# A change to a kernel

A Trainium2 kernel in raw Bass. Each change is traced through the code before it is run; then its result is given, and at the end why.

## The inputs

From the reference program:

~~~python
D_MODEL = 2048
BATCH = 1
SEQ = 512
DEPTH = 1
SGU_WIDTH = D_MODEL
SGU_GROUPS = 8
SGU_GROUP_DIM = SGU_WIDTH // SGU_GROUPS
SGU_CHUNK = 128
GLA_HEADS = 4
GLA_KEY_WIDTH = D_MODEL // 2
GLA_VALUE_WIDTH = D_MODEL
GLA_HEAD_K = GLA_KEY_WIDTH // GLA_HEADS
GLA_HEAD_V = GLA_VALUE_WIDTH // GLA_HEADS
GLA_GATE_RANK = 16
GLA_GATE_TEMP = 16.0
GLA_CHUNK = 64
PEER_HEADS = 8
PEER_N_KEYS = 128
PEER_N_EXPERTS = PEER_N_KEYS * PEER_N_KEYS
PEER_QUERY_DIM = 256
PEER_HALF = PEER_QUERY_DIM // 2
PEER_TOPK = 16
PEER_TOKEN_BLOCK = 64
EPS = 1e-6
IN_SPLIT_SIZES = (SGU_WIDTH, SGU_WIDTH,
                  GLA_KEY_WIDTH, GLA_KEY_WIDTH,
                  GLA_VALUE_WIDTH, GLA_VALUE_WIDTH,
                  GLA_GATE_RANK,
                  D_MODEL, D_MODEL)
IN_WIDTH = sum(IN_SPLIT_SIZES)
kernel_name = "hybrid_sgu_gla_peer_block"
_drawn_inputs = setup_inputs
def setup_inputs(seed: int = 0) -> dict:
    key = jax.random.key(seed)
    ks = jax.random.split(key, 20)
    f32 = jnp.float32
    L, D = DEPTH, D_MODEL
    def nrm(k, shape, scale):
        return jax.random.normal(k, shape, f32) * scale
    return {
        "x": jax.random.normal(ks[0], (BATCH, SEQ, D), f32),
        "g_mix": 1.0 + nrm(ks[1], (L, D), 0.02),
        "w_in": nrm(ks[2], (L, D, IN_WIDTH), D ** -0.5),
        "w_s": nrm(ks[3], (L, SGU_GROUPS, SGU_CHUNK, SGU_CHUNK), SGU_CHUNK ** -0.5),
        "b_s": 1.0 + nrm(ks[4], (L, SGU_GROUPS, SGU_CHUNK), 0.02),
        "ln_v_g": 1.0 + nrm(ks[5], (L, SGU_WIDTH), 0.02),
        "ln_v_b": nrm(ks[6], (L, SGU_WIDTH), 0.02),
        "w_alpha_up": nrm(ks[7], (L, GLA_GATE_RANK, GLA_KEY_WIDTH), GLA_GATE_RANK ** -0.5),
        "b_alpha": nrm(ks[8], (L, GLA_KEY_WIDTH), 0.02),
        "gla_norm_g": 1.0 + nrm(ks[9], (L, GLA_HEAD_V), 0.02),
        "w_branch_a": nrm(ks[10], (L, SGU_WIDTH, D), SGU_WIDTH ** -0.5),
        "w_branch_b": nrm(ks[11], (L, GLA_VALUE_WIDTH, D), GLA_VALUE_WIDTH ** -0.5),
        "w_out": nrm(ks[12], (L, D, D), D ** -0.5),
        "g_ffn": 1.0 + nrm(ks[13], (L, D), 0.02),
        "w_query": nrm(ks[14], (L, D, PEER_HEADS * PEER_QUERY_DIM), D ** -0.5),
        "sub_keys": nrm(ks[15], (L, PEER_HEADS, 2, PEER_N_KEYS, PEER_HALF), PEER_HALF ** -0.5),
        "expert_u": nrm(ks[16], (L, PEER_N_EXPERTS, D), D ** -0.5),
        "expert_v": nrm(ks[17], (L, PEER_N_EXPERTS, D), D ** -0.5),
        "g_final": 1.0 + nrm(ks[18], (D,), 0.02),
    }
def setup_inputs(seed=0):
    import zlib
    import numpy as np
    out = dict(_drawn_inputs(seed))
    spreads = {}
    factors = {'g_mix': 3.481,
     'b_s': 8.0,
     'ln_v_g': 8.0,
     'ln_v_b': 8.0,
     'b_alpha': 8.0,
     'gla_norm_g': 8.0,
     'g_ffn': 8.0,
     'w_query': 6.018,
     'sub_keys': 6.024,
     'expert_u': 6.629,
     'expert_v': 5.993,
     'g_final': 2.841}
    for name, (base, spread) in spreads.items():
        noise = np.random.default_rng([zlib.crc32(name.encode()), seed]).standard_normal(out[name].shape)
        drawn = base * np.exp(spread * noise) if base else spread * noise
        out[name] = __import__('jax').numpy.asarray(drawn.astype(out[name].dtype))
    for name, factor in factors.items():
        out[name] = (out[name] * factor).astype(out[name].dtype)
    return out
~~~

## The kernel

This version passes the check below. Parts that the changes do not touch are left out, as marked.

~~~python
from contextlib import ExitStack, contextmanager
import concourse.bass as bass
from concourse import mybir
F32 = mybir.dt.float32
F32R = mybir.dt.float32r
U32 = mybir.dt.uint32
BF16 = mybir.dt.bfloat16
ALU = mybir.AluOpType
ACT = mybir.ActivationFunctionType
AX_X = mybir.AxisListType.X
P = 128
T = 512
D = 2048
TT = T // P
KT = D // P
BW = 512
NB = D // BW
HEADS = 4
DK, DV = 256, 512
DT = DK // P
CHUNK = 64
# ... lines 22 to 25 left out
PH = 8
KEYS = 128
TOPK = 16
ETILES = 128
EG = 4
# ... lines 31 to 33 left out
WTOK = 4
STAGE_TOK = 32
DENSE_T = 3
DENSE = DENSE_T * P
SLOTS = PH * TOPK
ROW_BUFS = 4
VALUE_BUFS = 8
STAGES = DENSE // STAGE_TOK
STEPS = STAGE_TOK // WTOK
LEAD = 16
TURN = 2
FIRST_STEP = LEAD + TURN
# ... lines 46 to 51 stand in the diff
        self.base, self.k, self.total = start, 0, 0
    def next(self, by=1):
        self.k += by
# ... lines 55 to 59 left out
    unit, acc, evac, found = 0, 0, [1] * 4, {}
    for name, units, accs, reads in (
            ("v", KT, 3 * NB, (NB,) * 4), ("gates", 2 * KT, 0, (KT, KT, 0, 0)),
            ("spatial", KT, 0, (KT // 2, KT // 2, 0, 0)),
            ("alow", 1, 0, (0, 0, 1, 0)), ("attention", 12 * HEADS, 6 * HEADS, (3 * HEADS,) * 4),
            ("merge_spatial", KT, 0, (KT // 2, KT // 2, 0, 0)),
            ("merge_attention", KT, 0, (KT // 2, KT // 2, 0, 0)),
# ... lines 67 to 70 left out
        unit, acc, evac = unit + units, acc + accs, [e + r for e, r in zip(evac, reads)]
    assert unit == N_UNITS
    return found
AT = positions()
@contextmanager
def repeat(eng, n, *counts):
    with eng.Fori(0, n) as i:
        starts = [(c.base, c.k, c.total) for c, _ in counts]
        for c, per in counts:
            c.base, c.k = i * per + (c.base + c.k), 0
        yield i
        for (c, per), (_, _, total) in zip(counts, starts):
            assert c.total - total == per, (c.total - total, per)
# ... lines 84 to 90 stand in the diff
    return (DENSE_T * db + t) % 4
def program(nc, x, x_t, weights, g_mix, g_ffn, g_final, w_s_t, b_s, ln_g, ln_b, w_up, b_alpha, norm_g,
            keys_t, g_ffn_row, expert_u, expert_v, out):
    with ExitStack() as ctx:
        place = [nc.sbuf_base + 511 & ~511]
        def at(name, shape, dtype, offset):
            return nc.alloc_sbuf_tensor_at(name, shape, dtype, offset=offset)
# ... lines 98 to 101 left out
        region_x = room(64)
        x_high = at("x_high", [P, TT, KT, P], F32R, region_x)
        x_low = at("x_low", [P, TT, KT, P], F32R, region_x + 32 * 1024)
        raw = at("raw", [P, 2, D], F32, room(16))
        high = at("high", [P, 2, D], F32R, room(16))
        low = at("low", [P, 2, D], F32R, room(16))
        region_a = room(32)
        xa = at("xa", [P, TT, D], F32, region_a)
        region_b = room(32)
        xb = at("xb", [P, TT, D], F32, region_b)
# ... lines 112 to 183 left out
        listed = Region(region_c + 40 * 1024, end)
        slot_i = listed("slot_i", [P, SLOTS], U32)
# ... lines 186 to 191 stand in the diff
        masked = c("masked", [P, TT, KEYS])
        top_v = c("top_v", [P, TT, 2, TOPK])
        top_i = c("top_i", [P, TT, 2, TOPK], U32)
# ... lines 195 to 203 left out
        all_i = c("all_i", [P, TT, 2, PH, TOPK])
        all_best = c("all_best", [P, TT, PH, TOPK])
        all_pos = c("all_pos", [P, TT, PH, TOPK], U32)
# ... lines 207 to 212 stand in the diff
        expert_i = c("expert_i", [P, 2, TT, P])
        onehot16 = c("onehot16", [P, P, TOPK])
# ... lines 215 to 217 left out
        gate_high = c("gate_high", [P, DENSE], F32R)
        gate_low = c("gate_low", [P, DENSE])
# ... lines 220 to 224 left out
        fetched = [at(f"fetched{n}", [P, D], F32, where) for n, where in enumerate((
            region_x + 24 * 1024, region_x + 56 * 1024, region_c + 24 * 1024, region_c + 32 * 1024,
            region_x, region_x + 8 * 1024, region_x + 16 * 1024, region_x + 40 * 1024))]
        gffn_all = at("gffn_all", [P, D], F32, region_x + 56 * 1024)
# ... lines 229 to 234 left out
        bank = [ctx.enter_context(nc.psum_tensor(f"bank{b}", [P, BW], F32)) for b in range(2)]
        twin = ctx.enter_context(nc.psum_tensor("twin", [P, 2 * BW], F32))
        bank += [twin[:, b * BW:(b + 1) * BW] for b in range(2)]
# ... lines 238 to 243 stand in the diff
            return ctx.enter_context(nc.semaphore(name))
# ... lines 245 to 251 left out
        evac = [sem(f"evac{b}") for b in range(4)]
# ... lines 253 to 273 left out
        dve_step = sem("dve_step")
# ... lines 275 to 311 left out
        slots_done = sem("slots_done")
        slots_turned = sem("slots_turned")
# ... lines 314 to 319 stand in the diff
        rows_done = sem("rows_done")
# ... lines 321 to 339 left out
        def _(sp):
# ... lines 341 to 355 left out
            for n, t in enumerate((DENSE_T, *range(DENSE_T))):
                for half in range(NB // 2):
                    cols = slice((NB // 2 + half) * BW, (NB // 2 + half + 1) * BW)
                    sp.wait_ge(normed, TT * NB + n * (NB // 2) + half + 1)
                    sp.dma_start(out[t * P:(t + 1) * P, cols], xb[:, t, cols]).then_inc(out_done, 16)
        @block.gpsimd
        def _(pool):
            step = Count()
            def then(ins):
                ins.then_inc(pool_step, 1)
                pool.wait_ge(pool_step, step.next())
# ... lines 367 to 379 left out
            def low_part(slot):
                pool.wait_ge(high_done, unit.next())
                nc.gpsimd.tensor_tensor(low[:, slot, :], raw[:, slot, :], high[:, slot, :].bitcast(F32),
                                        ALU.subtract).then_inc(low_done, 1)
            unit.next()
            for piece in range(4):
                cols = slice(piece * BW, (piece + 1) * BW)
# ... lines 387 to 390 left out
                nc.gpsimd.tensor_tensor(low[:, 0, cols], raw[:, 0, cols], high[:, 0, cols].bitcast(F32),
                                        ALU.subtract).then_inc(first_low if piece < 3 else low_done, 1)
# ... lines 393 to 405 left out
            nc.gpsimd.tensor_tensor(halves[1][:, :, RANK:2 * RANK], halves[0][:, :, 0:RANK],
                                    halves[1][:, :, 0:RANK].bitcast(F32), ALU.subtract).then_inc(low_done, 1)
# ... lines 408 to 410 left out
            def fetch_row(table, slot, b):
# ... lines 412 to 427 stand in the diff
            fetched_u, fetched_v = 0, 0
            for n in range(ETILES):
                low_part((n + 1) % 2)
# ... lines 431 to 441 stand in the diff
                while fetched_v < wanted:
# ... lines 443 to 446 left out
        def _(act):
# ... lines 448 to 451 left out
            def then(ins):
                ins.then_inc(act_step, 1)
                act.wait_ge(act_step, step.next())
            def high_part(first=False):
# ... lines 456 to 460 left out
                nc.scalar.activation(high[:, slot, :], raw[:, slot, :], ACT.Copy).then_inc(high_done, 1)
                slot ^= 1
            def units(n):
                return [(unit, n), (slot_in[0], 8 * n), (slot_in[1], 8 * n)]
# ... lines 465 to 469 left out
            def high_of(k, tiles):
                nc.scalar.activation(x_high[:, :, k, :], tiles, ACT.Copy).then_inc(xh_done, 1)
            def load_sqrt():
                nc.scalar.activation(norm_root[:, 0:1], ident[:, 0:1], ACT.Sqrt)
            def root(n, t, part, sums, squares_before):
                act.wait_ge(ms_done, sums)
                act.wait_ge(sq_done, squares_before + t + 1)
                nc.scalar.activation(norm_root[:, t:t + 1], squares[:, part, t:t + 1], ACT.Sqrt,
                                     bias=norm_ms[:, t:t + 1], scale=1.0 / D).then_inc(root_done, 1)
            def square_sum(t, part, start, stop):
                nc.scalar.activation(xb[:, t, start:stop], xa[:, t, start:stop], ACT.Square,
                                     accum_out=squares[:, part, t:t + 1]).then_inc(sq_done, 1)
# ... lines 482 to 484 left out
            def first_high_part(piece):
                cols = slice(piece * BW, (piece + 1) * BW)
# ... lines 487 to 777 left out
            done, scans, used = Count(AT["query"]["unit"]), Count(), Count()
            def query_head(first):
                for p in range(2):
                    act.wait_ge(unit_done, done.next())
                    nc.scalar.activation(q_t[:, p, :], bank[p][:], ACT.Copy).then_inc(evac[p], 1)
                    high_part()
                for p in range(2):
                    act.wait_ge(scored, scans.next())
# ... lines 786 to 794 stand in the diff
            stored = [Count(), Count()]
            steps = Count()
            made = Count()
            def expert_unit(j, index, first=False):
                high_part()
# ... lines 800 to 808 stand in the diff
            def experts(n):
                return [*units(n), (done, n), (read[0], n // 2), (read[1], n // 2), (stored[0], 8 * n),
# ... lines 811 to 818 left out
            def pairs(n, index):
                with repeat(act, n, *experts(2)) as i:
                    for j in range(2):
                        expert_unit(j, index + (i * 2 + j))
# ... lines 823 to 832 stand in the diff
            ins.then_inc(slots_kept, 1)
            pairs(TURN // 2, LEAD)
            kept_stages = [Count(), Count()]
            def keep_stage(s, half, n):
                if n == 0:
                    act.wait_ge(step_out, steps.next(STEPS))
                kept_stages[half].next(16)
                firsts = slice(n * P // PIECES, (n + 1) * P // PIECES)
                groups = slice(n * P // PIECES // EG, (n + 1) * P // PIECES // EG)
                at_stage = retrieved_dram[groups, :, s, :] if isinstance(s, int) else retrieved_dram[
                    groups, :, bass.ds(s, 1), :].rearrange("g j a n -> g j (a n)")
# ... lines 844 to 852 stand in the diff
                    if after or q < STEPS - 1:
                        gate_parts((q + 1) % 2, s * STAGE_TOK + (q + 1) * WTOK)
            def load_pair(group, slot):
                one = act_dram[group * EG:(group + 1) * EG] if isinstance(group, int) else act_dram[
                    bass.ds(group * EG, EG)]
                act.dma_start(act_in[:, slot, :, :], one.rearrange("e p t -> p e t")).then_inc(pair_in[slot], 16)
                one = retrieved_dram[group] if isinstance(group, int) else retrieved_dram[
                    bass.ds(group, 1)].rearrange("a j s n -> (a j) s n")
                act.dma_start(gates_in[:, slot, :, :, :].rearrange("j s e t -> j s (e t)"), one).then_inc(
                    pair_in[slot], 16)
            products, lows = Count(), Count()
            def product_high(slot):
# ... lines 865 to 877 stand in the diff
                    keep_stage(STAGES - 1, 1, n)
                if n == TRAIL - 6:
                    for half in range(2):
                        act.wait_ge(stage_out[half], kept_stages[half].now())
                    load_pair(0, 0)
                if n == TRAIL - 5:
                    load_pair(1, 1)
# ... lines 885 to 890 stand in the diff
                    product_high(slot ^ 1)
# ... lines 892 to 899 left out
            act.wait_ge(al_done, lows.next())
# ... lines 901 to 907 stand in the diff
            product_high(1)
# ... lines 909 to 920 left out
            def last_squares(t, part, start, stop):
                nc.scalar.activation(junk[t][:, start:stop], xa[:, t, start:stop], ACT.Square,
                                     accum_out=squares[:, part, t:t + 1]).then_inc(sq_done, 1)
            def last_root(n, t):
                act.wait_ge(ms_done, 3 + n)
                act.wait_ge(sq_done, 2 * TT + (2 if n == 0 else 2 + DENSE_T + n))
                nc.scalar.activation(norm_root[:, t:t + 1], squares[:, 1, t:t + 1], ACT.Sqrt,
                                     bias=norm_ms[:, t:t + 1], scale=1.0 / D).then_inc(root_done, 1)
            def scale_first(n, t):
                act.wait_ge(inv_done, n + 1)
                for db in range(NB // 2):
                    where = xb[:, t, db * BW:(db + 1) * BW]
                    nc.scalar.activation(where, where, ACT.Copy, scale=norm_inv[:, t:t + 1]).then_inc(scaled, 1)
            def store_first(n, t):
                for db in range(NB // 2):
                    act.wait_ge(scaled, n * (NB // 2) + db + 1)
                    cols = slice(db * BW, (db + 1) * BW)
                    act.dma_start(out[t * P:(t + 1) * P, cols], xb[:, t, cols]).then_inc(out_done, 16)
# ... lines 939 to 964 left out
        def _(dve):
            step = Count()
            turns, xh = Count(), Count()
            def then(ins):
                ins.then_inc(dve_step, 1)
                dve.wait_ge(dve_step, step.next())
# ... lines 971 to 973 left out
            def scaled_blocks(t, *blocks):
                for b in blocks:
                    cols = slice(b * BW, (b + 1) * BW)
# ... lines 977 to 1197 left out
            def residual(nb, t):
# ... lines 1199 to 1202 left out
                where = xa[:, t, some(nb * BW, BW)]
                nc.vector.tensor_tensor(where, bank[t][:], where, ALU.add).then_inc(evac[t], 1)
# ... lines 1205 to 1208 left out
            nc.vector.tensor_scalar(norm_ms[:], squares[:, 0, :], 1.0 / D, EPS, ALU.mult, ALU.add).then_inc(ms_done, 1)
# ... lines 1210 to 1217 left out
            scans = Count()
            def take_wait():
                nc.vector.memset(wait_at[:], 0.0)
            def top16(values, masked_values, out_v, out_i, last_sem=None):
# ... lines 1222 to 1233 left out
                then(ins)
                take_wait()
                for t in range(TT):
                    ins = nc.vector.max_index(out_i(t)[:, 8:16], out_v(t)[:, 8:16], masked_values(t))
                return ins
            with repeat(dve, PH, (scans, 2), (step, 13)) as h:
                for p in range(2):
                    dve.wait_ge(scores_done, scans.next())
                    then(top16(lambda t: scores[:, p, t * P:(t + 1) * P], lambda t: masked[:, t, :],
                               lambda t: top_v[:, t, p, :], lambda t: top_i[:, t, p, :]))
# ... lines 1244 to 1257 left out
            best_v = all_best[:].rearrange("p t h k -> p (t h) k")
            nc.vector.tensor_copy(peer_sum[:, 0, :], best_v[:, :, 0])
            then(nc.vector.tensor_copy(peer_sum[:, 1, :], best_v[:, :, 0]))
            nc.vector.tensor_tensor(best_v, best_v,
                                    peer_sum[:, 0, :].unsqueeze(2).to_broadcast([P, TT * PH, TOPK]),
                                    ALU.subtract).then_inc(peer_diff, 1)
            pos_v = all_pos[:].rearrange("p t h k -> p t (h k)")
            nc.vector.tensor_single_scalar(pos_half[:, 0, :, :], pos_v, 4, ALU.logical_shift_right)
            then(nc.vector.tensor_single_scalar(pos_half[:, 1, :, :], pos_v, TOPK - 1, ALU.bitwise_and))
            then(nc.vector.tensor_copy(pos_f[:], pos_half[:]))
# ... lines 1268 to 1278 left out
            then(nc.vector.tensor_reduce(peer_sum[:, 0, :], best_v, AX_X, ALU.add))
            then(nc.vector.reciprocal(peer_sum[:, 1, :], peer_sum[:, 0, :]))
# ... lines 1281 to 1288 stand in the diff
            then(nc.vector.scalar_tensor_tensor(out=slot_i[:], in0=expert_i[:, 0, DENSE_T, :], scalar=float(KEYS),
                                                in1=expert_i[:, 1, DENSE_T, :], op0=ALU.mult, op1=ALU.add))
# ... lines 1291 to 1303 left out
            def gate_sum(step):
                s, token = step // STEPS, step % STEPS * WTOK
                half = s % 2
                dve.wait_ge(step_mm, step + 1)
                if token == 0 and s >= 2:
                    dve.wait_ge(stage_out[half], 16 * PIECES * (s // 2))
                nc.vector.tensor_reduce(stage[half][:, :, token:token + WTOK].rearrange("p i t -> p t i"), parts, AX_X,
# ... lines 1311 to 1341 stand in the diff
                    dot(dots)
# ... lines 1343 to 1349 stand in the diff
                dve.wait_ge(pair_in[slot], pairs[slot].next(32))
                acts = act_in[:, slot, :, :].rearrange("p e (s t) -> p e s t", t=STAGE_TOK)
                nc.vector.tensor_tensor(acts, acts, gates_in[:, slot, :, :, :].rearrange("p s e t -> p e s t"),
                                        ALU.mult).then_inc(product_done, 1)
            def product_low(slot):
                dve.wait_ge(ah_done, highs.next())
                nc.vector.tensor_tensor(a_low[slot][:], act_in[:, slot, :, :], a_high[slot][:].bitcast(F32),
                                        ALU.subtract).then_inc(al_done, 1)
            start = AT["values"]
            done, acc = Count(start["unit"]), Count(start["acc"])
            sums = 0
            def first_sum(n, t):
                dve.wait_ge(sq_done, 2 * TT + (1 if n == 0 else 2 + n))
                nc.vector.tensor_scalar(norm_ms[:, t:t + 1], squares[:, 0, t:t + 1], 1.0 / D, EPS, ALU.mult,
                                        ALU.add).then_inc(ms_done, 1)
            def gained(t, db):
                cols = slice(db * BW, (db + 1) * BW)
                nc.vector.tensor_tensor(xb[:, t, cols], xa[:, t, cols], gfin[:, cols], ALU.mult)
            def last_scale(n, t):
# ... lines 1369 to 1371 left out
                for db in range(NB // 2, NB):
                    cols = slice(db * BW, (db + 1) * BW)
                    nc.vector.scalar_tensor_tensor(out=xb[:, t, cols], in0=xa[:, t, cols], scalar=norm_inv[:, t:t + 1],
                                                   in1=gfin[:, cols], op0=ALU.mult, op1=ALU.mult).then_inc(normed, 1)
            product(0)
            product_low(0)
            for n in range(ETILES):
                slot, db = n // EG % 2, n % EG
                for t in range(DENSE_T):
                    if t < DENSE_T - 1:
                        dve.wait_ge(acc_done, acc.next())
# ... lines 1383 to 1388 stand in the diff
                        first_sum(t + 1, t)
                        last_scale(t + 1, t)
                    if n // EG < ETILES // EG - 1 and (db, t) == (0, 1):
# ... lines 1392 to 1394 left out
                if n == 1:
                    dve.wait_ge(slot_act_done, 1)
                    then(nc.vector.tensor_tensor(slot_w[:], slot_act[:], slot_gate[:], ALU.mult))
                while sums < sums_by(n + 1):
# ... lines 1399 to 1405 stand in the diff
                    dve.wait_ge(gfin_in, 16)
                    first_sum(0, DENSE_T)
                    for part in range(NB // 2):
                        gained(DENSE_T, part)
                if ETILES - NB <= n < ETILES - NB // 2:
                    for t in range(DENSE_T):
                        place, b = DENSE_T * db + t, value_bank(db, t)
                        dve.wait_ge(evac[b], AT["end"]["evac"][b] - DENSE_T + place // 4 + 1)
# ... lines 1414 to 1417 left out
        def _(pe):
            unit, slot = Count(), 0
            free = [Count() for _ in range(4)]
# ... lines 1421 to 1427 stand in the diff
                for k in range(KT):
# ... lines 1429 to 1439 stand in the diff
                slot ^= 1
            def block_unit(kg, refill=None, pause=lambda n: None):
# ... lines 1442 to 1629 left out
            column(0, tile_waits=2)
# ... lines 1631 to 1647 left out
            scans = Count()
            def query_head(h, first):
                if first:
                    turned_column(0, 5 * KT, normed_before=0)
                else:
                    column(0)
                column(1)
                if first:
                    pe.wait_ge(keys_in, 16)
                for p in range(2):
                    pe.wait_ge(evac[p], free[p].now(1))
                    if not first:
                        pe.wait_ge(scores_done, scans.next())
                    for t in range(TT):
                        k = skeys[:, p, :] if first else skeys[:, bass.ds(h * 2 + p, 1), :].rearrange(
                            "p a k -> p (a k)")
                        ins = nc.tensor.matmul(bank[4 + p][:, t * P:(t + 1) * P], q_t[:, p, t * P:(t + 1) * P], k,
                                               start=True, stop=True)
                    ins.then_inc(scored, 1)
# ... lines 1667 to 1675 stand in the diff
                             (6, all_best[:].rearrange("p t h k -> p t (h k)"))):
                for t in range(DENSE_T):
# ... lines 1678 to 1684 stand in the diff
                if not first:
                    pe.wait_ge(step_out, outs.next())
                for token in range(WTOK):
                    ins = nc.tensor.matmul(twin[:, token * 2 * P:(token + 1) * 2 * P], hit2[which][:, token, :],
# ... lines 1689 to 1704 stand in the diff
                    pe.wait_ge(al_done, lows.next())
                    for db in range(NB):
                        weights_ready()
                        for t in range(DENSE_T):
# ... lines 1709 to 1718 left out
                            ins.then_inc(acc_done if t < DENSE_T - 1 else unit_done, 1)
# ... lines 1720 to 1722 left out
def kernel(**inputs):
# ... lines 1724 to 1733 left out
    at = 0
# ... lines 1735 to 1774 left out
    ins = {name: nc.dram_tensor(name, value.shape, mybir.dt.from_np(value.dtype), kind="ExternalInput").ap()
           for name, value in arrays.items()}
# ... lines 1777 to 1780 left out
~~~

## The check

Each version is built for the chip and then run in the instruction-level simulator with its race detector on. The run must end, and the outputs must be finite and agree with the reference within bounds. A version can fail by a data race, a semaphore race, a deadlock, NaN or inf, wrong values, a read of memory that it has not written, or a refusal by the build. The simulator fills memory that was never written with NaN and refuses most reads of bytes that still belong to an earlier tile.

## Change 1, to the kernel above

~~~diff
--- before.py
+++ after.py
@@ -46,6 +46,12 @@
 TRAIL = ETILES - FIRST_STEP - STEPS * STAGES
 PIECES = 4
 N_CONST = 7
+EXTRA = 32
+COLS = DENSE - EXTRA
+EXTRA_SLOTS = P // EXTRA
+EXTRA_ROWS = SLOTS // EXTRA_SLOTS
+U_ROWS = SLOTS + EXTRA_ROWS
+EXTRA_GAP = 2
 N_UNITS = 1 + KT + 2 * KT + KT + HEADS * (2 * 2 + 4 + 4) + 4 * KT + ETILES + ETILES
 class Count:
     def __init__(self, start=0):
@@ -84,7 +90,20 @@
     for (c, per), (base, k, total) in zip(counts, starts):
         c.base, c.k, c.total = base + (k + n * per), 0, total + n * per
 def dots_by(unit):
-    return min(SLOTS, max(0, unit - FIRST_STEP) * SLOTS // (ETILES - FIRST_STEP - 4))
+    return min(U_ROWS, max(0, unit - FIRST_STEP) * U_ROWS // (ETILES - FIRST_STEP - 4))
+def row_order():
+    order, slots, extras = [], 0, 0
+    for n in range(U_ROWS):
+        if extras < EXTRA_ROWS and slots == 10 + EXTRA_GAP * extras:
+            order.append((True, extras))
+            extras += 1
+        else:
+            order.append((False, slots))
+            slots += 1
+    return order
+ROW_ORDER = row_order()
+LAST_EXTRA = ROW_ORDER.index((True, EXTRA_ROWS - 1)) + 1
+assert LAST_EXTRA <= dots_by(FIRST_STEP + 76)
 def sums_by(unit):
     return min(SLOTS, max(0, unit - 4) * SLOTS // (ETILES - 14))
 def value_bank(db, t):
@@ -186,6 +205,15 @@
         slot_gate = listed("slot_gate", [P, SLOTS])
         slot_act = listed("slot_act", [P, SLOTS])
         slot_w = listed("slot_w", [P, SLOTS])
+        extra_i = listed("extra_i", [P, EXTRA_ROWS], U32)
+        extra_gate = listed("extra_gate", [P, EXTRA_ROWS])
+        extra_act = listed("extra_act", [P, EXTRA_ROWS])
+        extra_turned = listed("extra_turned", [P, 32])
+        extra_w = extra_turned
+        extra_weights = listed("extra_weights", [P, 32])
+        x_pack = at("x_pack", [P, KT, DENSE], F32R, region_a)
+        low_pack = at("low_pack", [P, KT, DENSE], F32R, region_x)
+        wide_extra = at("wide_extra", [P, D], F32, region_a + 24 * 1024)
         c = Region(region_c, region_c + 40 * 1024)
         q_t = c("q_t", [P, 2, T])
         scores = c("scores", [P, 2, T])
@@ -207,6 +235,8 @@
         act_out = at("act_out", [P, 2, DENSE], F32, skeys_at)
         c = Region(region_b, region_b + 24 * 1024)
         pos_half = c("pos_half", [P, 2, TT, P], U32)
+        extra_slots = at("extra_slots", [P, SLOTS], U32, region_b + 24 * 1024)
+        extra_gates = at("extra_gates", [P, SLOTS], F32, region_b + 25 * 1024)
         picked = at("picked", [P, P, TOPK], F32, region_b)
         c.at = region_b + 8 * 1024
         pos_f = c("pos_f", [P, 2, TT, P])
@@ -238,6 +268,10 @@
         wide = ctx.enter_context(nc.psum_tensor("wide", [P, 4 * BW], F32))
         bank += [wide[:, b * BW:(b + 1) * BW] for b in range(4)]
         gates_dram = nc.dram_tensor("gates_dram", (2 * KT, P, T), F32).ap()
+        xa_dram = nc.dram_tensor("xa_dram", (TT, P, D), F32).ap()
+        extra_x_dram = nc.dram_tensor("extra_x_dram", (EXTRA_SLOTS, EXTRA, D), F32).ap()
+        extra_i_dram = nc.dram_tensor("extra_i_dram", (EXTRA_SLOTS, EXTRA, EXTRA_ROWS), U32).ap()
+        extra_gate_dram = nc.dram_tensor("extra_gate_dram", (EXTRA_SLOTS, EXTRA, EXTRA_ROWS), F32).ap()
         act_dram = nc.dram_tensor("act_dram", (ETILES, P, DENSE), F32).ap()
         retrieved_dram = nc.dram_tensor("retrieved_dram", (ETILES // EG, P, STAGES, EG * STAGE_TOK), F32).ap()
         def sem(name):
@@ -314,6 +348,20 @@
         slots_kept = sem("slots_kept")
         gffn_in = sem("gffn_in")
         listed_done = sem("listed_done")
+        xa_saved = sem("xa_saved")
+        xa_back = [sem(f"xa_back{db}") for db in range(NB)]
+        x_packed = sem("x_packed")
+        ones_made = sem("ones_made")
+        extra_x_saved = sem("extra_x_saved")
+        extra_x_in = sem("extra_x_in")
+        extra_named = sem("extra_named")
+        extra_saved = sem("extra_saved")
+        extra_in = sem("extra_in")
+        extra_acted = sem("extra_acted")
+        extra_weighted = sem("extra_weighted")
+        extra_w_saved = sem("extra_w_saved")
+        extra_w_in = sem("extra_w_in")
+        extra_rounded = sem("extra_rounded")
         rows_in = [sem(f"rows_in{b}") for b in range(VALUE_BUFS)]
         rows_used = sem("rows_used")
         slot_act_done = sem("slot_act_done")
@@ -412,16 +460,24 @@
                 nc.gpsimd.indirect_dma_start(
                     fetched[b][:], None, table,
                     bass.IndirectOffsetOnAxis(slot_i[:, slot:slot + 1], 0)).then_inc(rows_in[b], 16)
-            def fetch_u(slot):
-                if slot >= ROW_BUFS:
-                    pool.wait_ge(rows_used, slot - ROW_BUFS + 1)
-                fetch_row(expert_u, slot, slot % ROW_BUFS)
+            def fetch_u(n):
+                extra, which = ROW_ORDER[n]
+                if n >= ROW_BUFS:
+                    pool.wait_ge(rows_used, n - ROW_BUFS + 1)
+                if extra:
+                    if which == 0:
+                        pool.wait_ge(extra_in, 2 * 16)
+                    nc.gpsimd.indirect_dma_start(
+                        fetched[n % ROW_BUFS][:], None, expert_u,
+                        bass.IndirectOffsetOnAxis(extra_i[:, which:which + 1], 0)).then_inc(rows_in[n % ROW_BUFS], 16)
+                else:
+                    fetch_row(expert_u, which, n % ROW_BUFS)
             def fetch_v(slot):
                 b = slot % VALUE_BUFS
                 if slot >= VALUE_BUFS:
-                    pool.wait_ge(rows_used, SLOTS + slot - VALUE_BUFS + 1)
+                    pool.wait_ge(rows_used, U_ROWS + slot - VALUE_BUFS + 1)
                 elif b < ROW_BUFS:
-                    pool.wait_ge(rows_used, SLOTS - ROW_BUFS + b + 1)
+                    pool.wait_ge(rows_used, U_ROWS - ROW_BUFS + b + 1)
                 else:
                     pool.wait_ge(unit_done, AT["values"]["unit"])
                 fetch_row(expert_v, slot, b)
@@ -431,11 +487,11 @@
                 if n == LEAD + 1:
                     pool.wait_ge(listed_done, 1)
                 if n > LEAD:
-                    wanted = min(SLOTS, dots_by(n) + ROW_BUFS - 1, fetched_u + (1 if n < LEAD + 4 else 2))
+                    wanted = min(U_ROWS, dots_by(n) + ROW_BUFS - 1, fetched_u + (1 if n < LEAD + 4 else 2))
                     while fetched_u < wanted:
                         fetch_u(fetched_u)
                         fetched_u += 1
-            assert fetched_u == SLOTS
+            assert fetched_u == U_ROWS and U_ROWS % ROW_BUFS == 0
             for n in range(ETILES):
                 low_part((n + 1) % 2)
                 wanted = min(SLOTS, sums_by(n) + VALUE_BUFS // 2, fetched_v + 2)
@@ -786,9 +842,21 @@
                     if not first:
                         act.wait_ge(topped, used.next())
                     nc.scalar.activation(scores[:, p, :], bank[4 + p][:], ACT.Copy).then_inc(scores_done, 1)
+            def pack(tile, source, *ks):
+                for k in ks:
+                    nc.scalar.activation(tile[:, k, :].rearrange("p (t c) -> p t c", c=P),
+                                         source[:, 0:DENSE_T, k, :].bitcast(F32), ACT.Copy).then_inc(x_packed, 1)
             query_head(True)
-            with repeat(act, PH - 1, *units(2), (done, 2), (scans, 2), (used, 2)):
+            for t in range(TT):
+                act.dma_start(xa_dram[t], xa[:, t, :]).then_inc(xa_saved, 16)
+            rows_of = xb[P - EXTRA:P, DENSE_T - 1, :].unsqueeze(1).to_broadcast([EXTRA, EXTRA_SLOTS, D])
+            act.dma_start(extra_x_dram.rearrange("j i d -> i j d"), rows_of).then_inc(extra_x_saved, 16)
+            with repeat(act, PH - 5, *units(2), (done, 2), (scans, 2), (used, 2)):
                 query_head(False)
+            act.wait_ge(xa_saved, 16 * TT)
+            for g in range(4):
+                query_head(False)
+                pack(x_pack, x_high, *range(4 * g, 4 * g + 4))
             start = AT["experts"]
             done = Count(start["unit"])
             read = [Count(start["evac"][j]) for j in range(2)]
@@ -800,9 +868,11 @@
                 act.wait_ge(unit_done, done.next())
                 if not first:
                     act.wait_ge(act_stored[j], stored[j].now())
-                nc.scalar.activation(act_out[:, j, :], bank[j][:, 0:DENSE], ACT.Gelu).then_inc(evac[j], 1)
+                nc.scalar.activation(act_out[:, j, 0:COLS], bank[j][:, 0:COLS], ACT.Gelu).then_inc(evac[j], 1)
                 act.wait_ge(evac[j], read[j].next())
                 stored[j].next(16)
+                if first:
+                    act.wait_ge(ones_made, 1)
                 dst = act_dram[index] if isinstance(index, int) else act_dram[
                     bass.ds(index, 1)].rearrange("a p n -> (a p) n")
                 act.dma_start(dst, act_out[:, j, :]).then_inc(act_stored[j], 16)
@@ -823,10 +893,18 @@
             for j in range(2):
                 expert_unit(j, j, True)
             act.dma_start(gffn_all[:], g_ffn_row.partition_broadcast(P)).then_inc(gffn_in, 16)
-            pairs(2, 2)
+            act.wait_ge(extra_x_saved, 16)
+            act.dma_start(wide_extra[:], extra_x_dram.rearrange("j i d -> (j i) d")).then_inc(extra_x_in, 16)
+            for n in range(4):
+                expert_unit(n % 2, 2 + n)
+                pack(low_pack, x_low, *range(4 * n, 4 * n + 4))
             act.wait_ge(peer_diff, 1)
             nc.scalar.activation(all_best[:], all_best[:], ACT.Exp).then_inc(peer_exp, 1)
             pairs((LEAD - 6) // 2, 6)
+            act.wait_ge(extra_named, 1)
+            for dram, tile in ((extra_i_dram, extra_slots), (extra_gate_dram, extra_gates)):
+                act.dma_start(dram.rearrange("j i g -> i j g"),
+                              tile[P - EXTRA:P, :].rearrange("p (j g) -> p j g", j=EXTRA_SLOTS)).then_inc(extra_saved, 16)
             act.wait_ge(slots_turned, 1)
             for src, dst in ((4, idx1_t), (5, idx2_t), (6, gate_high)):
                 ins = nc.scalar.activation(dst[:], bank[src][:, 0:DENSE], ACT.Copy)
@@ -844,9 +922,11 @@
                 act.dma_start(at_stage.rearrange("g j n -> j g n"),
                               stage[half][:, firsts, :].rearrange("j (g e) t -> j g (e t)", e=EG)).then_inc(
                     stage_out[half], 16)
-            def stage_units(s, half, before=True, after=True):
+            def stage_units(s, half, before=True, after=True, between={}):
                 index = s * STEPS + FIRST_STEP
                 for q in range(STEPS):
+                    if q in between:
+                        between[q]()
                     expert_unit(q % 2, index + q)
                     if before and q % 2 == 0:
                         keep_stage(s - 1, 1 - half, q // 2)
@@ -865,13 +945,22 @@
                 act.wait_ge(product_done, products.next())
                 nc.scalar.activation(a_high[slot][:], act_in[:, slot, :, :], ACT.Copy).then_inc(ah_done, 1)
             gate_parts(0, 0)
+            act.wait_ge(extra_saved, 16 * 2)
+            for dram, tile in ((extra_i_dram, extra_i), (extra_gate_dram, extra_gate)):
+                act.dma_start(tile[:], dram.rearrange("j i g -> (j i) g")).then_inc(extra_in, 16)
             stage_units(0, 0, before=False)
             stage_units(1, 1)
             with repeat(act, STAGES // 2 - 2, *experts(2 * STEPS), (steps, 2 * STEPS), (made, 2 * STEPS),
                         *[(kept_stages[half], 16 * PIECES) for half in range(2)]) as i:
                 stage_units(i * 2 + 2, 0)
                 stage_units(i * 2 + 3, 1)
-            stage_units(STAGES - 2, 0)
+            def extra_acts():
+                act.wait_ge(rows_used, LAST_EXTRA)
+                nc.scalar.activation(extra_act[:], extra_act[:], ACT.Gelu).then_inc(extra_acted, 1)
+            def extra_rounds():
+                act.wait_ge(extra_weighted, 1)
+                nc.scalar.activation(gate_high[:, COLS:DENSE], extra_w[:], ACT.Copy).then_inc(extra_rounded, 1)
+            stage_units(STAGES - 2, 0, between={0: extra_acts, 3: extra_rounds})
             stage_units(STAGES - 1, 1, after=False)
             for n in range(TRAIL):
                 if n < PIECES:
@@ -885,6 +974,9 @@
                 if n == TRAIL - 2:
                     product_high(0)
                 expert_unit(n % 2, ETILES - TRAIL + n)
+            for db in range(NB):
+                cols = slice(db * BW, (db + 1) * BW)
+                act.dma_start(xa[:, :, cols], xa_dram[:, :, cols].rearrange("t p c -> p t c")).then_inc(xa_back[db], 16)
             def value_group(group, slot, prepare=True, load=True, n_high=4):
                 high_part()
                 if prepare:
@@ -901,7 +993,7 @@
             load_pair(2, 0)
             n_groups = ETILES // EG
             high_part()
-            act.wait_ge(rows_used, SLOTS)
+            act.wait_ge(rows_used, U_ROWS)
             nc.scalar.activation(slot_act[:], slot_act[:], ACT.Gelu).then_inc(slot_act_done, 1)
             for j in range(2):
                 act.wait_ge(act_stored[j], stored[j].now())
@@ -1281,8 +1373,17 @@
             nc.vector.tensor_tensor(best_v, best_v,
                                     peer_sum[:, 1, :].unsqueeze(2).to_broadcast([P, TT * PH, TOPK]),
                                     ALU.mult).then_inc(slots_done, 1)
+            nc.vector.memset(act_out[:, :, COLS:DENSE], 1.0).then_inc(ones_made, 1)
+            nc.vector.memset(extra_weights[:], 0.0)
+            dve.wait_ge(slots_done, 1)
+            nc.vector.tensor_copy(extra_gates[:], all_best[:, DENSE_T - 1, :, :].rearrange("p h k -> p (h k)"))
+            nc.vector.scalar_tensor_tensor(out=extra_slots[:], in0=expert_i[:, 0, DENSE_T - 1, :], scalar=float(KEYS),
+                                           in1=expert_i[:, 1, DENSE_T - 1, :], op0=ALU.mult,
+                                           op1=ALU.add).then_inc(extra_named, 1)
+            dve.wait_ge(gffn_in, 16)
+            dve.wait_ge(extra_x_in, 16)
+            nc.vector.tensor_tensor(wide_extra[:], wide_extra[:], gffn_all[:], ALU.mult)
             dve.wait_ge(slots_kept, 1)
-            dve.wait_ge(gffn_in, 16)
             then(nc.vector.tensor_tensor(gate_low[:], bank[6][:, 0:DENSE], gate_high[:].bitcast(F32), ALU.subtract))
             nc.vector.tensor_tensor(wide[:], xb[:, DENSE_T, :], gffn_all[:], ALU.mult)
             nc.vector.tensor_copy(slot_gate[:], all_best[:, DENSE_T, :, :].rearrange("p h k -> p (h k)"))
@@ -1311,31 +1412,45 @@
                                         ALU.add).then_inc(step_out, 1)
             def take():
                 n = taken.next() - 1
-                if n < SLOTS:
+                if n < U_ROWS:
                     b, uses = n % ROW_BUFS, n // ROW_BUFS + 1
                 else:
-                    b = (n - SLOTS) % VALUE_BUFS
-                    uses = (n - SLOTS) // VALUE_BUFS + 1 + (SLOTS // ROW_BUFS if b < ROW_BUFS else 0)
+                    b = (n - U_ROWS) % VALUE_BUFS
+                    uses = (n - U_ROWS) // VALUE_BUFS + 1 + (U_ROWS // ROW_BUFS if b < ROW_BUFS else 0)
                 dve.wait_ge(rows_in[b], 16 * uses)
                 return fetched[b]
-            def dot(slot):
+            def dot(n):
+                extra, which = ROW_ORDER[n]
                 where = take()
-                nc.vector.scalar_tensor_tensor(out=where[:], in0=where[:], scalar=1.0, in1=wide[:], op0=ALU.mult,
+                by, sums = (wide_extra, extra_act) if extra else (wide, slot_act)
+                nc.vector.scalar_tensor_tensor(out=where[:], in0=where[:], scalar=1.0, in1=by[:], op0=ALU.mult,
                                                op1=ALU.mult,
-                                               accum_out=slot_act[:, slot:slot + 1]).then_inc(rows_used, 1)
+                                               accum_out=sums[:, which:which + 1]).then_inc(rows_used, 1)
+            def extra_products():
+                dve.wait_ge(extra_acted, 1)
+                then(nc.vector.tensor_tensor(extra_weights[:, 0:EXTRA_ROWS], extra_act[:], extra_gate[:], ALU.mult))
+                nc.vector.transpose(extra_turned[:], extra_weights[:]).then_inc(extra_weighted, 1)
+            def extra_rest():
+                dve.wait_ge(extra_rounded, 1)
+                then(nc.vector.tensor_tensor(gate_low[:, COLS:DENSE], extra_w[:], gate_high[:, COLS:DENSE].bitcast(F32),
+                                             ALU.subtract))
             def weighted(slot):
                 where = take()
                 w = slot_w[:, slot:slot + 1]
                 if slot == 0:
                     nc.vector.tensor_scalar(wide[:], where[:], w, None, ALU.mult).then_inc(rows_used, 1)
                 else:
-                    dve.wait_ge(rows_used, SLOTS + slot)
+                    dve.wait_ge(rows_used, U_ROWS + slot)
                     nc.vector.scalar_tensor_tensor(out=wide[:], in0=where[:], scalar=w, in1=wide[:], op0=ALU.mult,
                                                    op1=ALU.add).then_inc(rows_used, 1)
             dots = 0
             gate_hits(0)
             for n in range(FIRST_STEP, ETILES):
                 at_step = n - FIRST_STEP
+                if at_step == (STAGES - 2) * STEPS + 1:
+                    extra_products()
+                if at_step == (STAGES - 2) * STEPS + 5:
+                    extra_rest()
                 if at_step + 1 < STAGES * STEPS:
                     gate_hits(at_step + 1)
                 while dots < dots_by(n + 1):
@@ -1343,7 +1458,7 @@
                     dots += 1
                 if at_step < STAGES * STEPS:
                     gate_sum(at_step)
-            assert dots == SLOTS
+            assert dots == U_ROWS
             pairs = [Count(), Count()]
             highs = Count()
             def product(slot):
@@ -1383,6 +1498,8 @@
                     else:
                         dve.wait_ge(unit_done, done.next())
                     where = xa[:, t, db * BW:(db + 1) * BW]
+                    if n < NB and t == 0:
+                        dve.wait_ge(xa_back[db], 16)
                     b = value_bank(db, t)
                     nc.vector.tensor_tensor(where, bank[b][:], where, ALU.add).then_inc(evac[b], 1)
                     if n == ETILES - 1:
@@ -1399,7 +1516,7 @@
                     weighted(sums)
                     sums += 1
                     if sums == SLOTS:
-                        dve.wait_ge(rows_used, 2 * SLOTS)
+                        dve.wait_ge(rows_used, U_ROWS + SLOTS)
                         nc.vector.tensor_tensor(xa[:, DENSE_T, :], wide[:], xa[:, DENSE_T, :],
                                                 ALU.add).then_inc(sparse_done, 1)
                 if n == ETILES - 5:
@@ -1421,7 +1538,7 @@
             filled = Count()
             def weights_ready():
                 pe.wait_ge(low_done, unit.next())
-            def column(b, tile_waits=None, tiles=TT, freeing=False):
+            def column(b, tile_waits=None, tiles=TT, freeing=False, cols=None):
                 nonlocal slot
                 weights_ready()
                 pe.wait_ge(evac[b], free[b].next())
@@ -1429,11 +1546,14 @@
                     if tile_waits is not None:
                         pe.wait_ge(xl_done, tile_waits * KT + k + 1)
                     w = slice(k * P, (k + 1) * P)
-                    o = bank[b][:, 0:tiles * P]
-                    nc.tensor.matmul(o, high[:, slot, w], x_high[:, 0:tiles, k, :], start=(k == 0), stop=False)
-                    nc.tensor.matmul(o, high[:, slot, w], x_low[:, 0:tiles, k, :], start=False, stop=False)
-                    ins = nc.tensor.matmul(o, low[:, slot, w], x_high[:, 0:tiles, k, :], start=False,
-                                           stop=(k == KT - 1))
+                    o, xh, xl = bank[b][:, 0:tiles * P], x_high[:, 0:tiles, k, :], x_low[:, 0:tiles, k, :]
+                    if cols is not None:
+                        o, xh = bank[b][:, 0:cols], x_pack[:, k, 0:cols]
+                        if cols == COLS:
+                            xl = low_pack[:, k, 0:cols]
+                    nc.tensor.matmul(o, high[:, slot, w], xh, start=(k == 0), stop=False)
+                    nc.tensor.matmul(o, high[:, slot, w], xl, start=False, stop=False)
+                    ins = nc.tensor.matmul(o, low[:, slot, w], xh, start=False, stop=(k == KT - 1))
                     if freeing and k < KT - 1:
                         ins.then_inc(x_free, 1)
                 ins.then_inc(unit_done, 1)
@@ -1667,9 +1787,11 @@
             query_head(0, True)
             with repeat(pe, PH - 1, *column_pair, (scans, 2)) as h:
                 query_head(h + 1, False)
+            pe.wait_ge(x_packed, KT)
             with repeat(pe, LEAD // 2, *column_pair):
-                column(0, tiles=DENSE_T)
-                column(1, tiles=DENSE_T)
+                column(0, tiles=DENSE_T, cols=DENSE)
+                column(1, tiles=DENSE_T, cols=DENSE)
+            pe.wait_ge(x_packed, 2 * KT)
             pe.wait_ge(scores_done, 2 * PH)
             pe.wait_ge(slots_done, 1)
             for b, slots in ((4, expert_i[:, 0, :, :]), (5, expert_i[:, 1, :, :]),
@@ -1678,7 +1800,7 @@
                     ins = nc.tensor.transpose(bank[b][:, t * P:(t + 1) * P], slots[:, t, :], ident[:])
             ins.then_inc(slots_turned, 1)
             for n in range(TURN):
-                column(n % 2, tiles=DENSE_T)
+                column(n % 2, cols=COLS)
             made, outs = Count(), Count()
             def gate_step(which, first=False):
                 pe.wait_ge(rows_done, made.next())
@@ -1689,16 +1811,16 @@
                                            rows[which][:, token, :, :], start=True, stop=True)
                 ins.then_inc(step_mm, 1)
             def gate_pair(first=False):
-                column(0, tiles=DENSE_T)
+                column(0, cols=COLS)
                 gate_step(0, first)
-                column(1, tiles=DENSE_T)
+                column(1, cols=COLS)
                 gate_step(1)
             gate_pair(first=True)
             with repeat(pe, STAGES * STEPS // 2 - 1, *column_pair, (made, 2), (outs, 2)):
                 gate_pair()
             with repeat(pe, TRAIL // 2, *column_pair):
-                column(0, tiles=DENSE_T)
-                column(1, tiles=DENSE_T)
+                column(0, cols=COLS)
+                column(1, cols=COLS)
             lows = Count()
             with repeat(pe, ETILES // EG // 2, (unit, 2 * NB), *banks(2 * NB * DENSE_T // 4), (lows, 2)):
                 for g in range(2):
~~~

### Trace

1. Hunks in order.
   - Constants: EXTRA=32, COLS=352, EXTRA_SLOTS=4, EXTRA_ROWS=32, U_ROWS=160. `dots_by` is rescaled and `row_order` added.
   - SBUF: extra tiles in `listed`; `x_pack` over `xa`, `low_pack` over `x_high`, `wide_extra` at `region_a` + 24 KiB; `extra_slots` and `extra_gates` at `region_b` + 24 and 25 KiB.
   - Four DRAM scratch tensors and fourteen semaphore names, four of them in `xa_back`.
   - Pool: `fetch_u` follows ROW_ORDER; thresholds use U_ROWS.
   - Act: `pack`, saves of `xa` and of rows of `xb`, a narrower Gelu, an `ones_made` wait in `expert_unit`, extra DMAs, extra Gelu and rounding, reload of `xa`.
   - DVE: ones memset, extra slots and gates, the product into `wide_extra`, dots over 160 rows, extra weights, an `xa_back` wait.
   - PE: `column(cols=...)` and `x_packed` waits.

2. Row order. Extras are inserted at slots = 10, 12, ..., 72, so extra k stands at position 10 + 3k: the first at 10 and the last at 103. LAST_EXTRA is therefore 104. `dots_by(18+76)` is 76·160 // (128−18−4) = 12160 // 106 = 114, so the assert holds. 160 % 4 = 0, and slots 73 to 127 follow the last extra. Row buffer uses are 40 per buffer, matching `U_ROWS // ROW_BUFS`. The counts agree.

3. `x_pack` spans 16·384·4 = 24 KiB, which is `xa` tiles 0 to 2, and `wide_extra` is tile 3. Does packing overwrite `xa` before it is saved? `act.wait_ge(xa_saved, 16 * TT)` waits for all 64 increments before the first pack, and the Trainium skill (DMA: Bandwidth & Descriptors) says the full increment means that the data has landed. The `wide_extra` load is issued later on the same sequencer. This closes. The reload of `xa` comes after the last `expert_unit`, whose `unit_done` follows the PE reads of `x_pack`, and after `rows_used >= 104`, which covers the reads of `wide_extra`. DVE waits `xa_back[db]` at n = 0..3 with t = 0. This closes too.

4. `low_pack` covers `region_x` to +24 KiB, that is `x_high` tiles 0 to 2. During LEAD, `column(0, tiles=DENSE_T, cols=DENSE)` takes xh from `x_pack` and xl from `x_low`, so `x_high` is no longer read. The packs begin after `expert_unit(0, 2)` has seen its `unit_done`, so the query columns are finished. PE waits `x_packed` 16 and then 32; Act alone increments it, 16 before LEAD and 16 inside. Does the wait for 32 starve? Packing needs units 2 to 5 only, and PE produces those before that wait. It does not.

5. The new wait in `expert_unit`: `if first: act.wait_ge(ones_made, 1)`. It is met at `expert_unit(j, j, True)` for j = 0, index 0. Who increments `ones_made`? Only `nc.vector.memset(act_out[:, :, COLS:DENSE], 1.0).then_inc(ones_made, 1)`, which stands on DVE after the multiply that ends `ALU.mult).then_inc(slots_done, 1)`. So DVE must first get through the whole softmax. Does that softmax need Act?

6. DVE's order is: subtract the maximum from `best_v` with `.then_inc(peer_diff, 1)`; positions and `expert_i`; then `tensor_reduce(peer_sum[:, 0, :], best_v, AX_X, ALU.add)`, reciprocal, multiply with `slots_done`, memset with `ones_made`. The sum is over exponentials. Their only producer is Act's `nc.scalar.activation(all_best[:], all_best[:], ACT.Exp).then_inc(peer_exp, 1)`. The DVE line that waits `peer_exp` falls in lines left out. The passing program increments that semaphore for this reader, and without the wait the reduce would race with the Exp in place over `all_best`.

7. Act's order by hand: query heads; `expert_unit(0, 0, True)`; `expert_unit(1, 1, True)`; `gffn_all` DMA; wait `extra_x_saved`; `wide_extra` DMA; four expert units with packs; `act.wait_ge(peer_diff, 1)`; Exp; `peer_exp` = 1. In the first unit Act sees `unit_done`, issues the Gelu, meets `evac[0]`, and then stops at `ones_made >= 1`. At that moment `ones_made` = 0 and `peer_exp` = 0. DVE can raise `peer_diff` to 1 and compute positions, but it stops at the sum with `peer_exp` = 0. Act's wait precedes the Exp in its own stream, and DVE's memset follows the sum in its own. Could another engine break the circle? No other printed line increments `ones_made` or `peer_exp`. The Trainium skill (The Big Picture) says each engine has its own instruction stream and synchronizes through semaphores, so a sequencer standing at a wait does not reach its later instructions. The circle is closed: Act waits for DVE's memset, and DVE waits for Act's Exp.

8. PE and Pool follow. PE columns wait for `evac` and for `low_done`; `high_part` on Act stops after the first expert unit, so both run dry. No other engine carries the kernel on.

9. Other places, briefly. `extra_slots` and `extra_gates` lie at `region_b` + 24 and 25 KiB. `xb` is [P, 4, 2048] float32 at `region_b`, so tile 3 starts at +24 KiB. DVE writes columns 0 to 127 and 256 to 383 of `xb[:, DENSE_T, :]` and later reads them in `nc.vector.tensor_tensor(wide[:], xb[:, DENSE_T, :], gffn_all[:], ALU.mult)`. That read is a fault, but it comes only after step 7's point.

10. The DMA into `extra_x_dram` reads `xb` tile 2, +16 to +24 KiB. By the region arithmetic `pos_f` is at +8, `expert_i` at +12 and `onehot16` at +16 to +24 KiB. `extra_x_saved` is waited on by Act alone. If the writer of `onehot16` runs before the `peer_exp` wait, nothing orders it with that DMA; the deciding lines are left out. This is a possible race beside the certain stall.

11. Operands: the DVE transpose on [P, 32] is in 32×32 blocks. For partition group j, `extra_turned` puts token in the free dimension and row in the partition, so partition 32j + g holds slot j·32 + g. That matches the `gate_high` columns 352 to 383. `extra_weights` is zeroed first. No fault here.

12. Weighing: the circle of steps 5 to 7 holds on every schedule and stops the first expert unit. The overwritten `xb` tile would matter only later. The unordered read of `xb` rests on unseen lines. The forecast is a hang.

Verdict before the run: it deadlocks (chance of passing: 3 in 100).

### Result

The version failed with a data race.

~~~text
RaceCondition: Single-core race (core 0)
WRITE(onehot16_140) without proper synchronization with prior op READ(xb_55) that updates extra_x_saved to 16, but this WRITE only waited on extra_x_saved >= 0. The prior op is SDMA packets on HWDGE queue of Activation (qActDynamicHW) engines 0,1,2,3,4,5,6,7,8,9,10,11,12,13,14,15 (#82 on engine 0).
Prior Instruction I-2879 : ACT DMACopy out=[dt.float32@extra_x_dram_set:[[2048, 32], [65536, 4], [1, 2048]]] in=[dt.float32@xb_55_set+790528:[[8192, 32], [0, 4], [1, 2048]]] queue=qActDynamicHW mode=Copy oob_is_err=True cce_op=AluOpType.bypass single_packet=False ant_dge_precooked=True  update:S[extra_x_saved]+=16
Current Instruction I-6100 : DVE TensorTensor wait:S[dve_step]>=169 out=[dt.float32@onehot16_140_set:[[2048, 128], [1, 2048]]] in=[dt.float32@iota16_60_set:[[16, 128], [0, 128], [1, 16]], dt.float32@pos_f_138_set:[[1024, 128], [1, 128], [0, 16]]] op=AluOpType.is_equal  update:S[dve_step]++1
~~~

## Trying a fix

Step 10 found it: DVE's `onehot16` write, I-6100 waiting only `dve_step`>=169, meets the `xb` read of I-2879, which raises `extra_x_saved` to 16. DVE needs that wait. The patch also cures steps 5 to 7 (`ones_made`) and step 9 (`extra_slots`, `extra_gates` over `xb` tile 3).

~~~diff
--- before.py
+++ after.py
@@ -236,6 +236,6 @@
         c = Region(region_b, region_b + 24 * 1024)
         pos_half = c("pos_half", [P, 2, TT, P], U32)
-        extra_slots = at("extra_slots", [P, SLOTS], U32, region_b + 24 * 1024)
-        extra_gates = at("extra_gates", [P, SLOTS], F32, region_b + 25 * 1024)
+        extra_slots = at("extra_slots", [P, SLOTS], U32, region_x + 24 * 1024)
+        extra_gates = at("extra_gates", [P, SLOTS], F32, region_x + 25 * 1024)
         picked = at("picked", [P, P, TOPK], F32, region_b)
         c.at = region_b + 8 * 1024
@@ -487,4 +487,5 @@
                 if n == LEAD + 1:
                     pool.wait_ge(listed_done, 1)
+                    pool.wait_ge(extra_saved, 2 * 16)
                 if n > LEAD:
                     wanted = min(U_ROWS, dots_by(n) + ROW_BUFS - 1, fetched_u + (1 if n < LEAD + 4 else 2))
@@ -1348,4 +1349,5 @@
                 nc.vector.tensor_copy(all_pos[:, :, bass.ds(h, 1), :].rearrange("p t a k -> p t (a k)"), pos[:])
             then(nc.vector.memset(peer_sum[:], 0.0))
+            nc.vector.memset(act_out[:, :, COLS:DENSE], 1.0).then_inc(ones_made, 1)
             best_v = all_best[:].rearrange("p t h k -> p (t h) k")
             nc.vector.tensor_copy(peer_sum[:, 0, :], best_v[:, :, 0])
@@ -1357,4 +1359,5 @@
             nc.vector.tensor_single_scalar(pos_half[:, 0, :, :], pos_v, 4, ALU.logical_shift_right)
             then(nc.vector.tensor_single_scalar(pos_half[:, 1, :, :], pos_v, TOPK - 1, ALU.bitwise_and))
+            dve.wait_ge(extra_x_saved, 16)
             then(nc.vector.tensor_copy(pos_f[:], pos_half[:]))
             for t in range(TT):
@@ -1374,5 +1377,4 @@
                                     peer_sum[:, 1, :].unsqueeze(2).to_broadcast([P, TT * PH, TOPK]),
                                     ALU.mult).then_inc(slots_done, 1)
-            nc.vector.memset(act_out[:, :, COLS:DENSE], 1.0).then_inc(ones_made, 1)
             nc.vector.memset(extra_weights[:], 0.0)
             dve.wait_ge(slots_done, 1)
~~~

DVE now waits for the full 16 before `onehot16`. The ones are set after the last `scores_done` wait, when PE has read `skeys`, and before the Exp is needed, so the circle opens. `extra_slots` and `extra_gates` move to `x_high` tile 3, dead by then, and Pool waits 32 on `extra_saved` before `fetched[0]` reuses it. The risk is an unseen tile at `region_x` + 24 KiB or one under the `listed` extras. Chance of passing: 72 in 100.

The patched version passed the check.

The pass bears out the `extra_x_saved` wait, which cures the race by a real order. The moved memset opens the circle of steps 5 to 7, and the move to `region_x` spares `xb` tile 3, but no run tested either hunk alone, and the patched version was not run on a chip. DVE gives up copying `pos_f` while the DMA may still run; a wait directly before the `onehot16` write would also do.

## Why change 1 failed

An engine's write to bytes that an earlier DMA reads must be ordered after that DMA's completion, for instance by a wait for its full count, of its own engine or through another engine that has waited. The rule comes from the message; the Trainium skill (DMA: Bandwidth & Descriptors) adds that only the full increment shows that a DMA is done. Before the change no printed DMA read these rows of `xb` ahead of the `onehot16` write; the printed output stores read `xb` only at the end of the kernel. So the printed lines had no such read for DVE to wait for.

On a chip the DMA has several query heads in which to finish, so a bad read is improbable, but nothing in the code guarantees it. Whether a run would be harmed is unclear.

The trace in hindsight. Step 10 reached the pair, but left it conditional ("If the writer of `onehot16` runs before the `peer_exp` wait"), and called it "a possible race beside the certain stall"; step 12 then set it aside because it "rests on unseen lines" and forecast a hang. Step 6 already put the positions and `expert_i` before the sum, and step 7 had DVE "compute positions" before stopping. The one-hot comparison takes `pos_f` and an iota, no exponential, so it needs nothing from Act's Exp. The message shows that it does stand ahead of the stall: behind the `peer_exp` wait it would have been ordered through Act, whose wait on `extra_x_saved` precedes the Exp. For these two accesses the detector asks for an order by semaphore, not for a schedule on which they collide, and the write stands ahead of the stall, so the race was met first.

The circle of steps 5 to 7 was not run to its end, but the printed order supports it, given the `peer_exp` wait in left-out lines. The patched version does not have it.

Step 9's overwrite of `xb` tile 3 is also absent there, and no run showed it as a failure.

Two counts in the trace are off, without effect on the verdict. In step 2 the last extra is inserted when `slots` is 72, so slots 72 to 127 follow it, not 73 to 127. In step 1 the fourteen names stand for seventeen semaphores, because `xa_back` is one name for four.

To carry over. When a change adds a DMA read of a buffer whose bytes are reused under another name, find the later engine writes to those bytes and check that each is ordered after the DMA's full completion count, by its own engine's wait or through another engine that has waited. Before ranking a stall above such a race, check whether the write stands ahead of the stalled instruction.
